# A change to a kernel

A Trainium2 kernel in raw Bass. Each change is traced through the code before it is run; then its result is given, and at the end why.

## The inputs

From the reference program:

~~~python
D_MODEL = 1024
BATCH = 1
SEQ = 256
DEPTH = 1
HEAD_DIM = 64
GRID_W = 64
NA_HEADS = 8
NA_WIN_ROWS = 8
NA_WIN_COLS = 16
NA_QCOL_BLOCK = 16
NA_KCOL_BLOCK = NA_QCOL_BLOCK + NA_WIN_COLS
DIL_CONFIGS = ((128, 1), (512, 4), (2048, 16))
DIL_HEADS_PER_GROUP = 4
DIL_N_GROUPS = len(DIL_CONFIGS)
DIL_QBLOCK = 64
ROT_DIM = HEAD_DIM // 4
ROPE_THETA = 500000.0
NA_WIDTH = NA_HEADS * HEAD_DIM
DIL_WIDTH = DIL_N_GROUPS * DIL_HEADS_PER_GROUP * HEAD_DIM
DIL_OUT_WIDTH = DIL_HEADS_PER_GROUP * HEAD_DIM
IN_WIDTH = 3 * NA_WIDTH + 3 * DIL_WIDTH + 2 * D_MODEL
PEER_HEADS = 8
PEER_NKEYS = 128
PEER_NEXPERTS = PEER_NKEYS * PEER_NKEYS
PEER_QDIM = 256
PEER_TOPK = 16
PEER_CHUNK = 256
PLE_DIM = 256
RMS_EPS = 1e-6
N_META = 16
EPS = 1e-6
SB_HEADS = 8
SB_HEAD_DIM = D_MODEL // 16
SB_WIDTH = SB_HEADS * SB_HEAD_DIM
SB_BLOCK = 128
GLA_HEADS = 4
GLA_DV = D_MODEL // 8
GLA_DK = GLA_DV // 2
GLA_WIDTH = GLA_HEADS * GLA_DV
GLA_KW = GLA_HEADS * GLA_DK
GLA_GATE_RANK = 16
def setup_inputs(seed=0):
    out = dict(first_inputs(seed))
    for name, value in second_inputs(seed + 1).items():
        if name != "x":
            out[name + "_2"] = value
    return out
def setup_inputs(seed=0):
    import zlib
    import numpy as np
    out = dict(_drawn_inputs(seed))
    spreads = {}
    factors = {'qk_norm_dil': 2.736,
     'norm_ple': 3.172,
     'b_gate_up_2': 2.716,
     'sb_norm_g_2': 9.507,
     'gla_norm_g_2': 16.177,
     'norm2_g_2': 9.083,
     'norm_f_g_2': 8.279}
    for name, (base, spread) in spreads.items():
        noise = np.random.default_rng([zlib.crc32(name.encode()), seed]).standard_normal(out[name].shape)
        drawn = base * np.exp(spread * noise) if base else spread * noise
        out[name] = jnp.asarray(drawn.astype(out[name].dtype))
    for name, factor in factors.items():
        out[name] = (out[name] * factor).astype(out[name].dtype)
    return out
~~~

## The kernel

This version passes the check below. Parts that the changes do not touch are left out, as marked.

~~~python
from contextlib import ExitStack
import numpy as np
import concourse.bass as bass
from concourse import mybir
F32 = mybir.dt.float32
U32 = mybir.dt.uint32
ALU = mybir.AluOpType
ACT = mybir.ActivationFunctionType
AX = mybir.AxisListType
P = 128
D = 1024
DC = D // P
TILES = 2
SEQ = TILES * P
EPS = 1e-6
NEG = -1e30
META = 16
HEAD = 64
NA_HEADS = 8
DIL_GROUPS, DIL_SLOTS = 3, 4
DIL_HEADS = DIL_GROUPS * DIL_SLOTS
GRID_W, GRID_ROWS = 64, SEQ // 64
# ... lines 23 to 25 left out
QK_HEADS = 2 * NA_HEADS + 2 * DIL_HEADS
PAIRS = QK_HEADS // 2
V_COLS = (NA_HEADS + DIL_HEADS) * HEAD
# ... lines 29 to 37 left out
RING = 8
ITERS = SLOTS // RING
DVE_SLOTS = (3, 7)
PE_SLOTS = tuple(s for s in range(RING) if s not in DVE_SLOTS)
PHASES = 4
PAIR_HEADS = 2
PICKS = PEER_HEADS // PAIR_HEADS
PICK_ITERS = ITERS // PICKS
WSLOTS = 4
UNIT = 2048
# ... lines 48 to 53 stand in the diff
N_LOADS = N_FIRST + TILES * N_TILE
_at = 0
CONST = {}
for _name, _n in (("ident", P), ("decay", (LEVELS + 2) * P), ("pairs", LEVELS * P), ("later", P), ("ones", P),
                  ("causal", P), ("causal_neg", P), ("iota", TOPK), ("rope", TILES * 2 * ROT_HALF),
                  ("na_cols", GRID_W), ("decay_meta", META)):
    CONST[_name] = (_at, _at + _n)
    _at += _n
N_CONST = _at
def constants():
# ... lines 64 to 73 left out
        half = 1 << (level - 1)
# ... lines 75 to 89 left out
    angle = np.arange(SEQ, dtype=np.float32)[:, None] * freq.astype(np.float32)[None]
# ... lines 91 to 103 left out
def build(nc, a, out):
    ctx = ExitStack()
    with ctx:
        def sb(name, shape, dt=F32):
            return ctx.enter_context(nc.sbuf_tensor(name, [P, *shape], dt))
        sems = {}
        def sem(name):
            if name not in sems:
                sems[name] = ctx.enter_context(nc.semaphore(name))
            return sems[name]
        ring = sb("ring", [RING, 2 * D])
# ... lines 115 to 118 left out
        X = sb("X", [TILES, D])
        hn = sb("hn", [TILES, D])
# ... lines 121 to 137 left out
        dot = sb("dot", [RING])
# ... lines 139 to 143 left out
        hstat = sb("hstat", [2, QK_HEADS])
        amax = sb("amax", [16])
        asum = sb("asum", [TILES, 16])
# ... lines 147 to 163 left out
        qkT = cut(flat, 0, PAIRS, SEQ)
        val = cut(flat, 5120, TILES, V_COLS)
        sig = cut(flat, 7680, TILES, 2 * D)
# ... lines 167 to 170 left out
        raw = cut(work, 0, TILES, QK_HEADS * HEAD)
        sq = cut(work, 5120, 512)
        qk_gain = cut(work, 6400, 4, HEAD)
        rot = cut(work, 5632, 4, 2 * DIL_HEADS * ROT_HALF)
        prob = [hn[:, b, 0:768] for b in range(2)]
        probT = cut(work, 5632, 2, 768)
# ... lines 177 to 186 left out
        ple_gate = cut(work, 0, D)
# ... lines 188 to 206 left out
        acc = ctx.enter_context(nc.psum_tensor("acc", [P, 2, 512], F32))
        bank = [ctx.enter_context(nc.psum_tensor(f"bank{b}", [P, 512], F32)) for b in range(BANKS + 1)]
        job = {}
        turns = {"short": 0, "out": 0}
        def place(name):
            assert name not in job, name
            if name[0] in ("stick_o", "gla_o"):
                b, turn = OUT_BANK, turns["out"]
                turns["out"] += 1
            else:
                b, turn = turns["short"] % BANKS, turns["short"] // BANKS
                turns["short"] += 1
            job[name] = (b, turn)
            return bank[b]
        def filled(eng, name):
            b, turn = job[name]
            eng.wait_ge(sem(f"bank_filled{b}"), turn + 1)
            return bank[b]
        def drained(eng, name):
            b, turn = job[name]
# ... lines 227 to 232 stand in the diff
        norm_no = {n: i for i, n in enumerate(NORMS)}
        GAIN_COL = {"mix": 0, "meta": 2, "ple": 1, "n1": 2}
        GAIN_ROW = {"ffn": 0, "n2": 1, "f": 2}
        def key_rows(k):
            return META if k == 0 else P
        def stick_tmp(k):
            return silu[0:META, :] if k == 0 else sb_tmp[:, k - 1, :]
        def norm_place(name):
            if name == "meta":
                return None, meta_x[0:META, :], meta_h[0:META, :], slice(0, META), META
            t = int(name[-1])
            return t, X[:, t, :], hn[:, t, :], slice(META + t * P, META + (t + 1) * P), P
# ... lines 245 to 267 left out
        def plan(phase, steps):
            for turn, names in steps.items():
                PLAN[phase].setdefault(turn, []).extend(names)
# ... lines 271 to 289 left out
        def _(pe):
            units = [0]
            def unit():
                n = units[0]
                units[0] += 1
                pe.wait_ge(sem(f"weights_in{n % WSLOTS}"), 16 * (n // WSLOTS + 1))
                return wring[:, n % WSLOTS, :]
            def begun(ins):
                ins.then_inc(sem("unit_begun"), 1)
            def open_bank(name):
                b = place(name)
                n, turn = job[name]
                if turn:
                    pe.wait_ge(sem(f"bank_drained{n}"), turn)
                return b
            def fill(ins, name):
                ins.then_inc(sem(f"bank_filled{job[name][0]}"), 1)
            def turn_rows(name, src, rows, chunks=DC):
                for half in range(-(-chunks // 4)):
                    b = open_bank((name, half))
                    n = min(4, chunks - 4 * half)
                    for i in range(n):
                        c = 4 * half + i
                        ins = nc.tensor.transpose(b[:, i * rows:(i + 1) * rows], src[:, c * P:(c + 1) * P],
                                                  ident[0:rows, 0:rows])
                    fill(ins, (name, half))
            def norm(name):
                _, _, rows, _, n = norm_place(name)
                pe.wait_ge(sem("rows_normed"), norm_no[name] + 1)
                turn_rows(name, rows, n)
            def to_rows(b, lo, w, cols, n_cols=256, rows=None, first=None):
                m = cols.stop - cols.start
                wv = w.rearrange("p (c n) -> p c n", c=DC)
                for c in range(DC):
                    ins = nc.tensor.matmul(b[0:m, lo:lo + n_cols], hT[:, c, cols], wv[:, c, :],
                                           start=(c == 0), stop=(c == DC - 1))
                    if c == 0 and first:
                        begun(ins)
                return ins
            def to_cols(b, w, cols, first=True, at=0):
                m = cols.stop - cols.start
                wv = w.rearrange("p (c n) -> p c n", c=DC)
                for ct in range(2):
                    for c in range(DC):
                        ins = nc.tensor.matmul(b[:, at + ct * m:at + (ct + 1) * m], wv[:, c, ct * P:(ct + 1) * P],
                                               hT[:, c, cols], start=(c == 0), stop=(c == DC - 1))
                        if first and ct == 0 and c == 0:
                            begun(ins)
                return ins
            tile_cols = [slice(META + t * P, META + (t + 1) * P) for t in range(TILES)]
            both = slice(META, META + SEQ)
            pe.wait_ge(sem("const_in"), 16)
            norm("mix0")
            norm("mix1")
# ... lines 344 to 408 stand in the diff
            for t in range(TILES):
                drained(pe, (("attnT", t), 1))
            for half in range(2):
                w = unit().rearrange("p (c n) -> p c n", c=4)
                for t in range(TILES):
                    b = open_bank(("na", half, t))
                    for c in range(4):
                        ins = nc.tensor.matmul(b[:, :], hT[:, c, tile_cols[t]], w[:, c, :], start=(c == 0), stop=(c == 3))
                        if c == 0 and t == 0:
                            begun(ins)
                    fill(ins, ("na", half, t))
            w = unit().rearrange("p (c n) -> p c n", c=2)
            for half in range(2):
                for t in range(TILES):
                    b = open_bank(("dil", half, t))
                    for c in range(2):
                        ins = nc.tensor.matmul(b[:, :], hT[:, 4 + c, tile_cols[t]], w[:, c, half * 512:(half + 1) * 512],
# ... lines 426 to 428 left out
                    fill(ins, ("dil", half, t))
            for t in range(TILES):
                pe.wait_ge(sem("merged"), t + 1)
                turn_rows(("mergedT", t), hn[:, t, :], P)
            for t in range(TILES):
                drained(pe, (("mergedT", t), 1))
            def project_out(name, tiles):
                for u in range(N_OUT):
                    w = unit()
                    for t in tiles:
                        if u % 2 == 0:
                            open_bank((name, u // 2, t))
                        b = bank[job[(name, u // 2, t)][0]]
                        ins = to_rows(b, 256 * (u % 2), w, tile_cols[t], first=(t == tiles[0]))
                        if u % 2:
                            fill(ins, (name, u // 2, t))
# ... lines 445 to 447 left out
            for t in range(TILES):
                drained(pe, (f"ffn{t}", 1))
            def query1(g):
                for h in (2 * g, 2 * g + 1):
                    fill(to_cols(open_bank(("query1", h)), unit(), both), ("query1", h))
                drained(pe, ("query1", 2 * g + 1))
# ... lines 454 to 467 left out
            def pick_keys(phase, g):
                if phase >= 2 and g == 0:
                    drained(pe, ("query2", phase - 2, 1))
# ... lines 471 to 474 left out
            def norm_cols(name):
                norm(name)
                drained(pe, (name, 1))
# ... lines 478 to 512 left out
            def gate_up(t):
                drained(pe, ("lr", t))
# ... lines 515 to 542 left out
            def stick_scores(t, hg):
                if hg == 0:
                    drained(pe, ("sbq", t))
                    drained(pe, ("sbk", t, 1))
# ... lines 547 to 568 left out
            def stick_out(t, hg):
                kbs = key_blocks(t)
                out_bank = open_bank(("stick_o", t)) if hg == 0 else bank[OUT_BANK]
                drained(pe, ("sbv", t))
                if t == 0:
                    drained(pe, ("sbv", "meta"))
                for k in range(len(kbs)):
                    drained(pe, ("stick_w", t, hg, k))
# ... lines 577 to 586 left out
            def gla_start(t):
                if t == 0:
                    drained(pe, ("gv", "meta"))
# ... lines 590 to 600 left out
                    drained(pe, "klast_meta")
# ... lines 602 to 606 left out
            def gla_decay(t, dt):
                if dt == 0:
                    pe.wait_ge(sem("log_decay"), t + 1)
                    drained(pe, ("gk", t))
# ... lines 611 to 616 left out
            def gla_heads(t, dt):
                out_bank = bank[OUT_BANK]
                if dt == 0:
                    open_bank(("gla_o", t))
                    drained(pe, ("gv", t))
                    drained(pe, "state0" if t else "state_meta")
# ... lines 623 to 649 left out
            def gla_end(t):
                if t == 0:
                    drained(pe, ("klast", t, 1))
# ... lines 653 to 657 left out
            def mixed_cols(t):
                pe.wait_ge(sem("mixed"), t + 1)
                turn_rows(("mixedT", t), hn[:, t, :], P)
                drained(pe, (("mixedT", t), 1))
# ... lines 662 to 681 left out
            for phase in range(PHASES):
                pe.wait_ge(sem("x_ready"), PHASE_OPEN[phase])
                if phase == 0:
                    pe.wait_ge(sem("attn_ready"), 2)
                for half in range(2):
                    nc.tensor.matmul(acc[:, half, :], zeros, decay[:, 0:512], start=True, stop=False)
                for steps, lo, hi in segments(phase):
                    background(steps)
                    with pe.Fori(phase * ITERS + lo, phase * ITERS + hi) as it:
                        for n, s in enumerate(PE_SLOTS):
                            pe.wait_ge(sem("diag_ready"), it * len(PE_SLOTS) + n + 1)
# ... lines 693 to 701 left out
        def _(pool):
            nc.gpsimd.memset(fence[:, :], 0.0).then_inc(sem("fence_set"), 1)
            pool.wait_ge(sem("fence_set"), 1)
            def gather(table, tile, it, i, s):
                nc.gpsimd.tensor_copy(slot_idx[:, s:s + 1], eidx[:, tile, bass.ds(i * RING + s, 1)]).then_inc(sem("idx_copied"), 1)
                pool.wait_ge(sem("idx_copied"), it * RING + s + 1)
                nc.gpsimd.tensor_tensor(fence[:, :], fence[:, :], fence[:, :], ALU.add)
                nc.gpsimd.indirect_dma_start(
                    out=ring[:, s, :], out_offset=None, in_=table,
                    in_offset=bass.IndirectOffsetOnAxis(ap=slot_idx[:, s:s + 1], axis=0)).then_inc(sem(f"row_in{s}"), 16)
            for phase in range(PHASES):
                tile = PHASE_TILE[phase]
                table = a["experts1"] if phase < 2 else a["experts2"]
                for g in range(PICKS):
                    pool.wait_ge(sem("experts_picked"), phase * PICKS + g + 1)
                    first = g * PICK_ITERS
                    if phase == 0 and g == 0:
# ... lines 719 to 721 left out
                        first = 1
# ... lines 723 to 728 left out
        def _(sp):
            sp.dma_start(X[:, 0, :], a["x"][0:P, :]).then_inc(sem("x_in"), 16)
            sp.dma_start(X[:, 1, :], a["x"][P:SEQ, :]).then_inc(sem("x_in"), 16)
# ... lines 732 to 747 left out
            for t in range(TILES):
                sp.wait_ge(sem("rows_normed"), norm_no[f"f{t}"] + 1)
                sp.dma_start(out[t * P:(t + 1) * P, :], hn[:, t, :]).then_inc(sem("out_written"), 16)
            sp.wait_ge(sem("out_written"), 32)
        @block.scalar
        def _(act):
# ... lines 754 to 760 left out
            def step(ins):
                after(mark(ins))
            def drain(ins, name):
                s, _ = drain_sem(name)
                ins.then_inc(s, 1)
# ... lines 766 to 776 left out
            assert SMALL_IN == 16 * len(small)
            def inv_rms(v, width, last=None):
                step(nc.scalar.activation(v, v, ACT.Ln, scale=1.0 / width, bias=EPS))
                ins = nc.scalar.activation(v, v, ACT.Exp, scale=-0.5)
                if last:
                    ins.then_inc(sem(last), 1)
                else:
                    step(ins)
            def norm(name):
# ... lines 786 to 789 left out
                elif name == "meta":
# ... lines 791 to 794 left out
                step(nc.scalar.activation(rows, x, ACT.Square, accum_out=v))
                inv_rms(v, D, "inv_rms")
            def norm_cols(name):
                if name[:-1] in ("ffn", "n2"):
                    turned(name, norm_place(name)[3])
            def turned(name, cols, chunks=DC):
                for half in range(-(-chunks // 4)):
                    b = filled(act, (name, half))
                    n = min(4, chunks - 4 * half)
                    drain(nc.scalar.copy(hT[:, 4 * half:4 * half + n, cols],
                                         b[:, 0:n * P].rearrange("p (c t) -> p c t", c=n)), (name, half))
# ... lines 806 to 852 stand in the diff
                turned(("mergedT", t), tile_cols[t])
            for name in ("ffn0", "ffn1"):
                norm(name)
                norm_cols(name)
            def next_gain(row, last):
                act.wait_ge(sem("rows_normed"), norm_no[last] + 1)
                act.dma_start(gain[:, :, :], a["gain"][row:row + 1].partition_broadcast(P)).then_inc(sem("next_gain_in"), 16)
            next_gain(1, "ffn1")
            def query1(g):
                for h in (2 * g, 2 * g + 1):
                    b = filled(act, ("query1", h))
                    drain(nc.scalar.copy(qpT[:, 2 * h:2 * h + 2, :], b[:, :].rearrange("p (c t) -> p c t", c=2)), ("query1", h))
            def pick(phase, g):
                act.wait_ge(sem("top_shifted"), PICKS * phase + g + 1)
                nc.scalar.activation(tk["exp"], tk["exp"], ACT.Exp).then_inc(sem("top_exp"), 1)
            query1(0)
            pick(0, 0)
            def ple_gate_(t, half):
                b = filled(act, ("ple_gate", t, half))
                drain(nc.scalar.activation(ple_gate[:, half * 512:(half + 1) * 512], b[:, :], ACT.Sigmoid), ("ple_gate", t, half))
            def log_sigmoid(name, rows, dst, signal):
                b = filled(act, name)
                step(nc.scalar.activation(dst, b[0:rows, 0:256], ACT.Abs))
                step(nc.scalar.activation(dst, dst, ACT.Exp, scale=-1.0))
                nc.scalar.activation(dst, dst, ACT.Ln, bias=1.0).then_inc(sem(signal), 1)
            def new_cols(t):
                return (0, META + P) if t == 0 else (META + P, P)
            def sbk_(t):
                at, n = new_cols(t)
                for i in range(2):
                    b = filled(act, ("sbk", t, i))
                    drain(nc.scalar.copy(sbk[:, 2 * i:2 * i + 2, at:at + n],
                                         b[:, 0:2 * n].rearrange("p (c t) -> p c t", c=2)), ("sbk", t, i))
            def sbq_(t):
                b = filled(act, ("sbq", t))
                drain(nc.scalar.mul(sbq, b[:, :].rearrange("p (c t) -> p c t", c=4), HEAD ** -0.5), ("sbq", t))
            def low_rank(t):
# ... lines 890 to 892 left out
                drain(nc.scalar.copy(lrT[0:RANK, META + P - n:META + P], b[0:RANK, 0:n]), ("lr", t))
            def gla_keys(t):
                _, n = new_cols(t)
                b = filled(act, ("gk", t))
                drain(nc.scalar.copy(gkT[:, :, META + P - n:META + P], b[:, 0:2 * n].rearrange("p (c t) -> p c t", c=2)), ("gk", t))
                b = filled(act, ("gq", t))
                drain(nc.scalar.mul(gqT, b[:, 0:2 * P].rearrange("p (c t) -> p c t", c=2), GLA_DK ** -0.5), ("gq", t))
# ... lines 900 to 903 left out
            def token_rows(name, t, dst, dst_meta):
                b = filled(act, (name, t))
                drain(nc.scalar.copy(dst, b[:, :]), (name, t))
                if t == 0:
                    b = filled(act, (name, "meta"))
                    drain(nc.scalar.copy(dst_meta, b[0:META, :]), (name, "meta"))
# ... lines 910 to 913 left out
            def gr(t):
                b = filled(act, ("gr", t))
                nc.scalar.activation(silu, b[:, :], ACT.Sigmoid).then_inc(sem("gr_sigmoid"), 1)
            def stick_scores(t, hg):
# ... lines 918 to 927 left out
                for k in reversed(range(nkb)):
                    after(done[k])
                    nc.scalar.activation(stick_tmp(k), stick_tmp(k), ACT.Ln, bias=1.0).then_inc(sem("stick_soft"), 1)
            def stick_sums(t, hg):
                if hg:
                    act.wait_ge(sem("stick_half"), t + 1)
                for k in reversed(range(t + 2)):
                    n = META if k == 0 else P
                    b = filled(act, ("stick_w", t, hg, k))
                    drain(nc.scalar.activation(sb_a[0:n, k, :], b[0:n, :], ACT.Exp), ("stick_w", t, hg, k))
            def gla_start(t):
                if t == 0:
                    b = filled(act, "decay_meta")
                    drain(nc.scalar.activation(klm, b[:, 0:2 * META].rearrange("p (c t) -> p c t", c=2), ACT.Exp), "decay_meta")
                    b = filled(act, "klast_meta")
                    drain(nc.scalar.copy(klast[0:META, :, :], b[0:META, 0:2 * P].rearrange("p (c t) -> p c t", c=2)), "klast_meta")
            def gla_decay(t, dt):
                if dt:
                    act.wait_ge(sem("gla_qk"), 2 * t + 1)
                for i in range(3):
                    n = min(512, (LEVELS + 2) * P - 512 * i)
                    b = filled(act, ("decay", t, dt, i))
                    drain(nc.scalar.activation(expd[:, 512 * i:512 * i + n], b[:, 0:n], ACT.Exp), ("decay", t, dt, i))
            def gla_heads(t, dt):
                if t == 0:
# ... lines 953 to 955 left out
                    drain(nc.scalar.copy(klast[:, dt, :], b[:, 0:P]), ("klast", t, dt))
# ... lines 957 to 962 left out
            def query2(t, i):
                b = filled(act, ("query2", t, i))
                drain(nc.scalar.copy(query2T[:, 4 * i:4 * i + 4, :], b[:, :].rearrange("p (c t) -> p c t", c=4)), ("query2", t, i))
# ... lines 966 to 976 left out
            for phase in range(PHASES):
                for steps, lo, hi in segments(phase):
                    background(steps)
                    with act.Fori(phase * ITERS + lo, phase * ITERS + hi) as it:
                        for s in range(RING):
                            act.wait_ge(sem("dots"), it * RING + s + 1)
                            nc.scalar.activation(act_dot[:, s:s + 1], dot[:, s:s + 1], ACT.Gelu).then_inc(sem("gelu"), 1)
            norm("f1")
        @block.vector
        def _(dve):
# ... lines 987 to 993 left out
            def step(ins):
                after(mark(ins))
            def drain(ins, name):
                s, n = drain_sem(name)
                ins.then_inc(s, 1)
                dve.wait_ge(s, n)
            def norm(name):
# ... lines 1001 to 1004 left out
                if kind in GAIN_ROW:
# ... lines 1006 to 1009 left out
                    ins = nc.vector.scalar_tensor_tensor(out=rows, in0=x, scalar=stat[0:n, k:k + 1],
                                                         in1=gain[:, 0, :], op0=ALU.mult, op1=ALU.mult)
                    ins.then_inc(sem("rows_normed"), 1)
                    return
                nc.vector.tensor_scalar(rows, x, stat[0:n, k:k + 1], None, ALU.mult).then_inc(sem("rows_normed"), 1)
            def norm_cols(name):
# ... lines 1016 to 1022 left out
                for half in range(2):
                    b = filled(dve, (name, half))
                    drain(nc.vector.tensor_tensor(hT[:, 4 * half:4 * half + 4, cols],
                                                  b[:, 0:4 * n].rearrange("p (c t) -> p c t", c=4),
                                                  g[:, 4 * half:4 * half + 4].unsqueeze(2).to_broadcast([P, 4, n]), ALU.mult), (name, half))
            dve.wait_ge(sem("const_in"), 16)
            for name in ("mix0", "mix1", "meta"):
                norm(name)
                norm_cols(name)
# ... lines 1032 to 1048 stand in the diff
                step(nc.vector.tensor_tensor(r, r, hstat[:, t, :].unsqueeze(2).to_broadcast([P, QK_HEADS, HEAD]), ALU.mult))
                at = 0
                for k, heads in enumerate((NA_HEADS, NA_HEADS, DIL_HEADS, DIL_HEADS)):
                    v = r[:, at:at + heads, :]
                    step(nc.vector.tensor_tensor(v, v, qk_gain[:, k, :].unsqueeze(1).to_broadcast([P, heads, HEAD]), ALU.mult))
                    at += heads
                x1 = r[:, 2 * NA_HEADS:, 0:ROT_HALF]
                x2 = r[:, 2 * NA_HEADS:, ROT_HALF:2 * ROT_HALF]
                rope = cst("rope")[:, t * 2 * ROT_HALF:(t + 1) * 2 * ROT_HALF]
                cos, sin = [rope[:, k * ROT_HALF:(k + 1) * ROT_HALF].unsqueeze(1).to_broadcast([P, 2 * DIL_HEADS, ROT_HALF]) for k in range(2)]
                p = [rot[:, k, :].rearrange("p (h d) -> p h d", d=ROT_HALF) for k in range(4)]
                for dst, u, v in ((p[0], x1, cos), (p[1], x2, sin), (p[2], x2, cos), (p[3], x1, sin)):
                    step(nc.vector.tensor_tensor(dst, u, v, ALU.mult))
                step(nc.vector.tensor_tensor(x1, p[0], p[1], ALU.subtract))
                nc.vector.tensor_tensor(x2, p[2], p[3], ALU.add).then_inc(sem("qk_ready"), 1)
            for t in range(TILES):
                for u in range(8):
                    n = 8 * t + u
                    if n >= 2:
                        filled(dve, (("probT", (n - 2) // 8, (n - 2) % 8), 0 if (n - 2) % 8 < 4 else 1))
                    p = prob[n % 2]
                    m = amax[:, 2 * (n % 2):2 * (n % 2) + 2]
                    if u < 4:
                        b = filled(dve, ("score", t, u, 0))
                        j = 2 - 2 * t
                        pv = p[:, 0:512].rearrange("p (h k) -> p h k", h=2)
                        drain(nc.vector.scalar_tensor_tensor(out=pv, in0=b[:, :].rearrange("p (h k) -> p h k", h=2), scalar=HEAD ** -0.5,
                                                             in1=na_bias[:, na_head(u, 0):na_head(u, 1) + 1:2, j * GRID_W:(j + 4) * GRID_W],
                                                             op0=ALU.mult, op1=ALU.add), ("score", t, u, 0))
                        nc.vector.tensor_reduce(m, pv, AX.X, ALU.max, negate=True).then_inc(sem("score_max"), 1)
                    else:
                        for half in range(2):
                            w = 512 if half == 0 else 256
                            c = slice(512 * half, 512 * half + w)
                            b = filled(dve, ("score", t, u, half))
                            drain(nc.vector.scalar_tensor_tensor(out=p[:, c], in0=b[:, 0:w], scalar=HEAD ** -0.5, in1=dil_mask[:, t, c],
                                                                 op0=ALU.mult, op1=ALU.add), ("score", t, u, half))
                        nc.vector.tensor_reduce(m[:, 0:1], p, AX.X, ALU.max, negate=True).then_inc(sem("score_max"), 1)
                dve.wait_ge(sem("weighed"), 8 * (t + 1))
                step(nc.vector.reciprocal(arec[:, 0:12], asum[:, t, 0:12]))
                step(nc.vector.tensor_tensor(attn[t][:, 0:512].rearrange("p (h d) -> p h d", d=HEAD),
                                             acc[:, 0, :].rearrange("p (h d) -> p h d", d=HEAD),
                                             arec[:, 0:8].unsqueeze(2).to_broadcast([P, 8, HEAD]), ALU.mult))
# ... lines 1092 to 1094 left out
                ins.then_inc(sem("attn_ready"), 1)
            for half in range(2):
                c = slice(512 * half, 512 * half + 512)
                for t in range(TILES):
                    b = filled(dve, ("na", half, t))
                    drain(nc.vector.tensor_tensor(hn[:, t, c], sig[:, t, c], b[:, :], ALU.mult), ("na", half, t))
            for half in range(2):
                c = slice(512 * half, 512 * half + 512)
                for t in range(TILES):
                    b = filled(dve, ("dil", half, t))
                    g = sig[:, t, D + 512 * half:D + 512 * half + 512]
                    drain(nc.vector.tensor_tensor(g, g, b[:, :], ALU.mult), ("dil", half, t))
# ... lines 1107 to 1109 left out
            for half in range(2):
                for t in range(TILES):
                    c = slice(512 * half, 512 * half + 512)
                    b = filled(dve, ("out1", half, t))
                    drain(nc.vector.tensor_tensor(X[:, t, c], X[:, t, c], b[:, :], ALU.add), ("out1", half, t))
                    if half:
                        nc.vector.tensor_copy(amax[:, 12:13], X[:, t, 0:1]).then_inc(sem("x_ready"), 1)
# ... lines 1117 to 1119 left out
            def top16(sources, last_read=None):
# ... lines 1121 to 1126 left out
                for k, (src, gone, v, i) in enumerate(sources):
                    ins = nc.vector.match_replace(gone, v[:, 0:8], src, -3.0e38)
                    if last_read and last_read[k]:
                        drain(ins, last_read[k])
# ... lines 1131 to 1146 left out
            def pick(phase, g):
# ... lines 1148 to 1184 left out
                nc.vector.tensor_tensor(pairs_of(gates[:, t, here]), tk["exp"],
                                        top_sum.unsqueeze(2).to_broadcast([P, PAIR_HEADS, TOPK]), ALU.mult).then_inc(sem("experts_picked"), 1)
# ... lines 1187 to 1189 left out
            def ple_up(t):
                for half in range(2):
                    c = slice(512 * half, 512 * half + 512)
                    drained(dve, ("ple_gate", t, half))
                    b = filled(dve, ("ple", t, half))
                    drain(nc.vector.tensor_tensor(ple_gate[:, c], ple_gate[:, c], b[:, :], ALU.mult), ("ple", t, half))
                nc.vector.tensor_tensor(X[:, t, :], X[:, t, :], ple_gate, ALU.add).then_inc(sem("x_ready"), 1)
            def log_sigmoid(name, rows, dst, signal):
                b, _ = job[name]
                z = bank[b]
                drain(nc.vector.scalar_tensor_tensor(out=dst, in0=z[0:rows, 0:256], scalar=0.0, in1=dst, op0=ALU.min, op1=ALU.subtract), name)
                nc.vector.tensor_scalar(dst, dst, 1.0 / GLA_TAU, None, ALU.mult).then_inc(sem(signal), 1)
# ... lines 1202 to 1210 left out
            def gr(t):
                dve.wait_ge(sem("gr_sigmoid"), t + 1)
                b, _ = job[("gr", t)]
                drain(nc.vector.tensor_tensor(silu, silu, bank[b][:, :], ALU.mult), ("gr", t))
            def stick_log(t, hg):
                nkb = t + 2
                for k in reversed(range(nkb)):
# ... lines 1218 to 1224 left out
                    drain(nc.vector.scalar_tensor_tensor(out=lv, in0=b[0:n, :], scalar=0.0, in1=tmp, op0=ALU.max, op1=ALU.add), ("stick_z", t, hg, k))
# ... lines 1226 to 1235 left out
            def attention_sums(name, t, half):
                b = filled(dve, (name, t))
                drain(nc.vector.tensor_copy(hn[:, t, 512 * half:512 * half + 512], b[:, :]), (name, t))
            def gla_start(t):
                if t == 0:
                    drained(dve, "decay_meta")
                    nc.vector.tensor_tensor(klm, klm, gkT[:, :, 0:META], ALU.mult).then_inc(sem("key_meta"), 1)
                    b = filled(dve, "state_meta")
                    for h in range(GLA_HEADS):
# ... lines 1245 to 1248 left out
                        else:
                            drain(ins, "state_meta")
            def gla_qk(t, dt):
                for i in range(3):
                    drained(dve, ("decay", t, dt, i))
# ... lines 1254 to 1263 left out
            def gla_heads(t, dt):
                for h in (2 * dt, 2 * dt + 1):
                    if h:
                        dve.wait_ge(sem("gla_weights"), GLA_HEADS * t + h)
                    for half in range(2):
                        b = filled(dve, ("gla_a", t, h, half))
                        ls = slice(4 * half, 4 * half + 4)
                        drain(nc.vector.tensor_tensor(gla_a[:, ls, :], b[:, :].rearrange("p (l t) -> p l t", l=4), pairs[:, ls, :], ALU.mult),
# ... lines 1272 to 1274 left out
            def gla_end(t):
                attention_sums("gla_o", t, 1)
                if t == 0:
                    b = filled(dve, "state0")
                    for h in range(GLA_HEADS):
                        e = HEAD * (h % 2)
                        ins = nc.vector.scalar_tensor_tensor(out=state[e:e + HEAD, h // 2, :], in0=state[e:e + HEAD, h // 2, :],
                                                             scalar=arec[e:e + HEAD, h // 2:h // 2 + 1], in1=b[e:e + HEAD, h * P:(h + 1) * P],
                                                             op0=ALU.mult, op1=ALU.add)
                        if h < GLA_HEADS - 1:
                            step(ins)
                        else:
                            drain(ins, "state0")
            def mixed_rows(t):
                for k, heads in enumerate((SB_HEADS, GLA_HEADS)):
                    o = hn[:, t, 512 * k:512 * k + 512]
                    step(nc.vector.tensor_tensor(sq2, o, o, ALU.mult))
                    ins = nc.vector.tensor_reduce(hstat[:, k, 0:heads], sq2.rearrange("p (h d) -> p h d", h=heads), AX.X, ALU.add)
                    if k == 0:
                        step(ins)
# ... lines 1295 to 1297 left out
                for k, (heads, w) in enumerate(((SB_HEADS, HEAD), (GLA_HEADS, GLA_DV))):
                    o = hn[:, t, 512 * k:512 * k + 512]
                    ov = o.rearrange("p (h d) -> p h d", h=heads)
                    step(nc.vector.tensor_tensor(ov, ov, hstat[:, k, 0:heads].unsqueeze(2).to_broadcast([P, heads, w]), ALU.mult))
                    step(nc.vector.tensor_tensor(o, o, head_gain[:, k, :], ALU.mult))
                o = hn[:, t, 512:D]
                nc.vector.tensor_tensor(o, o, silu, ALU.mult).then_inc(sem("mixed"), 1)
            def out2(t, half):
# ... lines 1306 to 1308 left out
                drain(nc.vector.tensor_tensor(X[:, t, c], X[:, t, c], b[:, :], ALU.add), name)
                if half:
                    nc.vector.tensor_copy(amax[:, 12:13], X[:, t, 0:1]).then_inc(sem("x_ready"), 1)
# ... lines 1312 to 1316 left out
                     "mixed_rows": mixed_rows, "out2": out2, "final": final}
            def background(steps):
                for name, *where in steps:
                    if name in STEPS:
                        STEPS[name](*where)
            for phase in range(PHASES):
                t = PHASE_TILE[phase]
                for steps, lo, hi in segments(phase):
# ... lines 1325 to 1335 stand in the diff
                                nc.vector.tensor_scalar(diag[:, s, :], ident, act_dot[:, s:s + 1], gate,
                                                        ALU.mult, ALU.mult).then_inc(sem("diag_ready"), 1)
                            else:
                                n = DVE_SLOTS.index(s)
                                nc.vector.tensor_tensor(weight[:, n:n + 1], act_dot[:, s:s + 1], gate, ALU.mult).then_inc(sem("weight_ready"), 1)
# ... lines 1341 to 1346 stand in the diff
                nc.vector.tensor_tensor(rows, rows, acc[:, :, :], ALU.add).then_inc(sem("x_ready"), 1)
            norm("f1")
SMALL_IN = 16 * 7
STICK_BASE = [0, 4]
def units_of(w, width=256):
    n = w.shape[1]
    return [np.ascontiguousarray(w[:, c:c + width].reshape(w.shape[0] // P, P, width).transpose(1, 0, 2)).reshape(P, -1)
            for c in range(0, n, width)]
def layout(i):
# ... lines 1356 to 1366 left out
    assert len(units) == N_UNITS and all(u.shape == (P, UNIT) for u in units)
    qc = np.arange(P) % GRID_W
    half = np.arange(P) // GRID_W
    rows = np.arange(6)[None, :, None] + 5 - half[:, None, None]
    cols = np.clip(np.arange(GRID_W)[None, None] - qc[:, None, None] + NA_WIN_COLS - 1, 0, 2 * NA_WIN_COLS - 2)
    bias = i["na_rel_bias"][0][:, rows, cols].transpose(1, 0, 2, 3)
# ... lines 1373 to 1375 left out
    return {
# ... lines 1377 to 1381 left out
        "na_bias": bias.reshape(P, NA_HEADS, 6 * GRID_W),
# ... lines 1383 to 1388 left out
        "pT": i["p"][0, 0].T.reshape(2, P, SEQ).transpose(1, 0, 2),
# ... lines 1390 to 1404 left out
~~~

## The check

Each version is built for the chip and then run in the instruction-level simulator with its race detector on. The run must end, and the outputs must be finite and agree with the reference within bounds. A version can fail by a data race, a semaphore race, a deadlock, NaN or inf, wrong values, a read of memory that it has not written, or a refusal by the build. The simulator fills memory that was never written with NaN and refuses most reads of bytes that still belong to an earlier tile.

## Change 1, to the kernel above

~~~diff
--- before.py
+++ after.py
@@ -48,6 +48,9 @@
 BANKS = 5
 OUT_BANK = BANKS
 N_IN, N_BRANCH, N_OUT, N_Q1 = 23, 3, 4, 8
+N_GATES = 8
+ATT_UNITS = 4 + DIL_SLOTS
+assert TILES * ATT_UNITS == 2 * N_GATES
 N_FIRST = N_IN + N_BRANCH + N_OUT + N_Q1
 N_TILE = 4 + 1 + 12 + 4 + 4
 N_UNITS = N_FIRST + N_TILE
@@ -227,6 +230,8 @@
             eng.wait_ge(sem(f"bank_drained{b}"), turn + 1)
         def drain_sem(name):
             return sem(f"bank_drained{job[name][0]}"), job[name][1] + 1
+        def in_block(u):
+            return divmod(u if u < N_IN - N_GATES else u + 1, 2)
         def na_head(u, i):
             return 4 * (u // 2) + u % 2 + 2 * i
         NORMS = ["mix0", "mix1", "meta", "ffn0", "ffn1", "ple0", "n10", "n20", "ple1", "n11", "n21", "f0", "f1"]
@@ -344,65 +349,69 @@
             norm("meta")
             for t in range(TILES):
                 drained(pe, (f"mix{t}", 1))
-            for u in range(N_IN):
+            def project_in(u):
                 w = unit()
-                blk, side = divmod(u if u < N_IN - 8 else u + 1, 2)
+                blk, side = in_block(u)
                 for t in range(TILES):
                     name = ("in", blk, t)
                     if side == 0:
                         open_bank(name)
                     ins = to_rows(bank[job[name][0]], 256 * side, w, tile_cols[t], first=(t == 0))
-                    if side or u == N_IN - 9:
+                    if side or u == N_IN - N_GATES - 1:
                         fill(ins, name)
+            for u in range(N_IN - N_GATES):
+                project_in(u)
             for t in range(TILES):
                 pe.wait_ge(sem("qk_ready"), t + 1)
                 turn_rows(("qkT", t), raw[:, t, :], P, PAIRS)
             for t in range(TILES):
                 drained(pe, (("qkT", t), 4))
-            for t in range(TILES):
+            def scores(n):
+                t, u = divmod(n, ATT_UNITS)
                 q_cols = slice(t * P, (t + 1) * P)
-                def scores(u):
-                    for i in range(2 if u < 4 else 3):
+                for i in range(2 if u < 4 else 3):
+                    if u < 4:
+                        qh, kh = na_head(u, i), NA_HEADS + na_head(u, i)
+                    else:
+                        qh = 2 * NA_HEADS + i * DIL_SLOTS + u - 4
+                        kh = qh + DIL_HEADS
+                    if i % 2 == 0:
+                        b = open_bank(("score", t, u, i // 2))
+                    e = HEAD * (qh % 2)
+                    ins = nc.tensor.matmul(b[:, (i % 2) * SEQ:(i % 2 + 1) * SEQ], qkT[e:e + HEAD, qh // 2, q_cols],
+                                           qkT[e:e + HEAD, kh // 2, :], start=True, stop=True)
+                    if i == 1 or (u >= 4 and i == 2):
+                        fill(ins, ("score", t, u, i // 2))
+            def weigh(n):
+                t, u = divmod(n, ATT_UNITS)
+                pe.wait_ge(sem("prob_ready"), n + 1)
+                turn_rows(("probT", t, u), prob[n % 2], P, 4 if u < 4 else 6)
+                drained(pe, (("probT", t, u), 0 if u < 4 else 1))
+                if n == 0:
+                    drained(pe, ("in", 7, 1))
+                if n == ATT_UNITS:
+                    pe.wait_ge(sem("attn_ready"), 1)
+                pt = probT[:, n % 2, :]
+                for i in range(2 if u < 4 else 1):
+                    blocks = 2 if u < 4 else 6
+                    for k in range(blocks):
                         if u < 4:
-                            qh, kh = na_head(u, i), NA_HEADS + na_head(u, i)
+                            h = na_head(u, i)
+                            o, col = acc[:, 0, h * HEAD:(h + 1) * HEAD], h * HEAD
+                            p = pt[:, (2 * i + k) * P:(2 * i + k + 1) * P]
                         else:
-                            qh = 2 * NA_HEADS + i * DIL_SLOTS + u - 4
-                            kh = qh + DIL_HEADS
-                        if i % 2 == 0:
-                            b = open_bank(("score", t, u, i // 2))
-                        e = HEAD * (qh % 2)
-                        ins = nc.tensor.matmul(b[:, (i % 2) * SEQ:(i % 2 + 1) * SEQ], qkT[e:e + HEAD, qh // 2, q_cols],
-                                               qkT[e:e + HEAD, kh // 2, :], start=True, stop=True)
-                        if i == 1 or (u >= 4 and i == 2):
-                            fill(ins, ("score", t, u, i // 2))
-                def weigh(u):
-                    n = t * 8 + u
-                    pe.wait_ge(sem("prob_ready"), n + 1)
-                    turn_rows(("probT", t, u), prob[n % 2], P, 4 if u < 4 else 6)
-                    drained(pe, (("probT", t, u), 0 if u < 4 else 1))
-                    if n in (0, 8):
-                        drained(pe, ("in", 7, 1))
-                        if n:
-                            pe.wait_ge(sem("attn_ready"), 1)
-                    pt = probT[:, n % 2, :]
-                    for i in range(2 if u < 4 else 1):
-                        blocks = 2 if u < 4 else 6
-                        for k in range(blocks):
-                            if u < 4:
-                                h = na_head(u, i)
-                                o, col = acc[:, 0, h * HEAD:(h + 1) * HEAD], h * HEAD
-                                p = pt[:, (2 * i + k) * P:(2 * i + k + 1) * P]
-                            else:
-                                o = acc[:, 1, (u - 4) * HEAD:(u - 3) * HEAD]
-                                col = (NA_HEADS + (k // 2) * DIL_SLOTS + u - 4) * HEAD
-                                p = pt[:, k * P:(k + 1) * P]
-                            ins = nc.tensor.matmul(o, p, val[:, k % 2, col:col + HEAD], start=(k == 0), stop=(k == blocks - 1))
-                    ins.then_inc(sem("weighed"), 1)
-                scores(0)
-                for u in range(8):
-                    if u + 1 < 8:
-                        scores(u + 1)
-                    weigh(u)
+                            o = acc[:, 1, (u - 4) * HEAD:(u - 3) * HEAD]
+                            col = (NA_HEADS + (k // 2) * DIL_SLOTS + u - 4) * HEAD
+                            p = pt[:, k * P:(k + 1) * P]
+                        ins = nc.tensor.matmul(o, p, val[:, k % 2, col:col + HEAD], start=(k == 0), stop=(k == blocks - 1))
+                ins.then_inc(sem("weighed"), 1)
+            scores(0)
+            for n in range(TILES * ATT_UNITS):
+                if n + 1 < TILES * ATT_UNITS:
+                    scores(n + 1)
+                if n % 2 == 0:
+                    project_in(N_IN - N_GATES + n // 2)
+                weigh(n)
             for t in range(TILES):
                 pe.wait_ge(sem("attn_ready"), t + 1)
                 turn_rows(("attnT", t), attn[t], P, 6)
@@ -806,47 +815,52 @@
             tile_cols = [slice(META + t * P, META + (t + 1) * P) for t in range(TILES)]
             for name in ("mix0", "mix1", "meta"):
                 norm(name)
-            for blk in range(12):
+            for blk in range(5):
                 for t in range(TILES):
-                    if blk < 5:
-                        b = filled(act, ("in", blk, t))
-                        if blk or t:
-                            act.wait_ge(sem("squares_summed"), 2 * blk + t)
-                        step(nc.scalar.activation(sq, b[:, :], ACT.Square))
-                        drain(nc.scalar.copy(raw[:, t, blk * 512:(blk + 1) * 512], b[:, :]), ("in", blk, t))
-                    elif blk >= 8:
-                        b = filled(act, ("in", blk, t))
-                        drain(nc.scalar.activation(sig[:, t, (blk - 8) * 512:(blk - 7) * 512], b[:, :], ACT.Sigmoid), ("in", blk, t))
+                    b = filled(act, ("in", blk, t))
+                    if blk or t:
+                        act.wait_ge(sem("squares_summed"), 2 * blk + t)
+                    step(nc.scalar.activation(sq, b[:, :], ACT.Square))
+                    drain(nc.scalar.copy(raw[:, t, blk * 512:(blk + 1) * 512], b[:, :]), ("in", blk, t))
             for t in range(TILES):
                 act.wait_ge(sem("squares_summed"), 10)
                 inv_rms(hstat[:, t, :], HEAD, "qk_inv_rms")
+            for blk in range(5, 8):
+                n = 512 if blk < 7 else 256
+                for t in range(TILES):
+                    b = filled(act, ("in", blk, t))
+                    drain(nc.scalar.copy(val[:, t, (blk - 5) * 512:(blk - 5) * 512 + n], b[:, 0:n]), ("in", blk, t))
             for t in range(TILES):
                 for j in range(5):
                     b = filled(act, (("qkT", t), j))
                     drain(nc.scalar.copy(qkT[:, 4 * j:4 * j + 4, t * P:(t + 1) * P],
                                          b[:, :].rearrange("p (c t) -> p c t", c=4)), (("qkT", t), j))
-            for t in range(TILES):
-                for u in range(8):
-                    n = 8 * t + u
-                    act.wait_ge(sem("score_max"), n + 1)
-                    p = prob[n % 2]
-                    if u < 4:
-                        for i in range(2):
-                            v = p[:, i * SEQ:(i + 1) * SEQ]
-                            ins = nc.scalar.activation(v, v, ACT.Exp, bias=amax[:, 2 * (n % 2) + i:2 * (n % 2) + i + 1],
-                                                       accum_out=asum[:, t, na_head(u, i):na_head(u, i) + 1])
-                            if i == 0:
-                                step(ins)
-                    else:
-                        ins = nc.scalar.activation(p, p, ACT.Exp, bias=amax[:, 2 * (n % 2):2 * (n % 2) + 1],
-                                                   accum_out=asum[:, t, 4 + u:5 + u])
-                    ins.then_inc(sem("prob_ready"), 1)
-                    for half in range(1 if u < 4 else 2):
-                        b = filled(act, (("probT", t, u), half))
-                        if half == 0 and n >= 2:
-                            act.wait_ge(sem("weighed"), n - 1)
-                        w = 512 if half == 0 else 256
-                        drain(nc.scalar.copy(probT[:, n % 2, 512 * half:512 * half + w], b[:, 0:w]), (("probT", t, u), half))
+            for n in range(TILES * ATT_UNITS):
+                t, u = divmod(n, ATT_UNITS)
+                act.wait_ge(sem("score_max"), n + 1)
+                p = prob[n % 2]
+                if u < 4:
+                    for i in range(2):
+                        v = p[:, i * SEQ:(i + 1) * SEQ]
+                        ins = nc.scalar.activation(v, v, ACT.Exp, bias=amax[:, 2 * (n % 2) + i:2 * (n % 2) + i + 1],
+                                                   accum_out=asum[:, t, na_head(u, i):na_head(u, i) + 1])
+                        if i == 0:
+                            step(ins)
+                else:
+                    ins = nc.scalar.activation(p, p, ACT.Exp, bias=amax[:, 2 * (n % 2):2 * (n % 2) + 1],
+                                               accum_out=asum[:, t, 4 + u:5 + u])
+                ins.then_inc(sem("prob_ready"), 1)
+                for half in range(1 if u < 4 else 2):
+                    b = filled(act, (("probT", t, u), half))
+                    if half == 0 and n >= 2:
+                        act.wait_ge(sem("weighed"), n - 1)
+                    w = 512 if half == 0 else 256
+                    drain(nc.scalar.copy(probT[:, n % 2, 512 * half:512 * half + w], b[:, 0:w]), (("probT", t, u), half))
+                if n % 4 == 2:
+                    blk = 8 + n // 4
+                    for g in range(TILES):
+                        b = filled(act, ("in", blk, g))
+                        drain(nc.scalar.activation(sig[:, g, (blk - 8) * 512:(blk - 7) * 512], b[:, :], ACT.Sigmoid), ("in", blk, g))
             for t in range(TILES):
                 turned(("attnT", t), tile_cols[t], 6)
             for t in range(TILES):
@@ -1032,17 +1046,11 @@
             dve.wait_ge(sem("masks_in"), 32)
             bias = na_bias.rearrange("p h (j k) -> p (h j) k", k=GRID_W)
             step(nc.vector.tensor_tensor(bias, bias, cst("na_cols").unsqueeze(1).to_broadcast([P, NA_HEADS * 6, GRID_W]), ALU.add))
-            for blk in range(8):
+            for blk in range(5):
                 for t in range(TILES):
-                    if blk < 5:
-                        b_, turn = job[("in", blk, t)]
-                        dve.wait_ge(sem(f"bank_drained{b_}"), turn + 1)
-                        nc.vector.tensor_reduce(hstat[:, t, 8 * blk:8 * blk + 8], sq.rearrange("p (h d) -> p h d", d=HEAD),
-                                                AX.X, ALU.add).then_inc(sem("squares_summed"), 1)
-                    else:
-                        n = 512 if blk < 7 else 256
-                        b = filled(dve, ("in", blk, t))
-                        drain(nc.vector.tensor_copy(val[:, t, (blk - 5) * 512:(blk - 5) * 512 + n], b[:, 0:n]), ("in", blk, t))
+                    drained(dve, ("in", blk, t))
+                    nc.vector.tensor_reduce(hstat[:, t, 8 * blk:8 * blk + 8], sq.rearrange("p (h d) -> p h d", d=HEAD),
+                                            AX.X, ALU.add).then_inc(sem("squares_summed"), 1)
             for t in range(TILES):
                 dve.wait_ge(sem("qk_inv_rms"), t + 1)
                 r = raw[:, t, :].rearrange("p (h d) -> p h d", d=HEAD)
@@ -1325,11 +1333,7 @@
                     background(steps)
                     with dve.Fori(lo, hi) as i:
                         it = i + phase * ITERS
-                        for s in range(RING):
-                            dve.wait_ge(sem(f"row_in{s}"), (it + 1) * 16)
-                            u = ring[:, s, 0:D]
-                            nc.vector.tensor_tensor_reduce(out=u, in0=u, in1=hn[:, t, :], scale=1.0, scalar=0.0, op0=ALU.mult, op1=ALU.add,
-                                                           accum_out=dot[:, s:s + 1]).then_inc(sem("dots"), 1)
+                        def finish(s):
                             dve.wait_ge(sem("gelu"), it * RING + s + 1)
                             gate = gates[:, t, bass.ds(i * RING + s, 1)]
                             if s in PE_SLOTS:
@@ -1341,6 +1345,14 @@
                                 dve.wait_ge(sem("weight_ready"), it * len(DVE_SLOTS) + n + 1)
                                 nc.vector.scalar_tensor_tensor(out=X[:, t, :], in0=ring[:, s, D:], scalar=weight[:, n:n + 1], in1=X[:, t, :],
                                                                op0=ALU.mult, op1=ALU.add).then_inc(sem("slot_free_dve"), 1)
+                        for s in range(RING):
+                            dve.wait_ge(sem(f"row_in{s}"), (it + 1) * 16)
+                            u = ring[:, s, 0:D]
+                            nc.vector.tensor_tensor_reduce(out=u, in0=u, in1=hn[:, t, :], scale=1.0, scalar=0.0, op0=ALU.mult, op1=ALU.add,
+                                                           accum_out=dot[:, s:s + 1]).then_inc(sem("dots"), 1)
+                            if s:
+                                finish(s - 1)
+                        finish(RING - 1)
                 dve.wait_ge(sem("peer_sum"), phase + 1)
                 dve.wait_ge(sem("slot_free_dve"), (phase + 1) * ITERS * len(DVE_SLOTS))
                 rows = X[:, t, :].rearrange("p (h d) -> p h d", h=2)
~~~

### Trace

1. The hunks, in order.
 - Constants: `N_GATES = 8`, `ATT_UNITS = 4 + DIL_SLOTS` = 8, and an assert that 2 * 8 == 2 * 8.
 - `in_block(u)`: maps a weight unit to a block and a side.
 - PE: the input projection becomes `project_in(u)`. Units 0..14 run before attention. Units 15..22 (blocks 8..11, the gates) run inside the attention loop, one at each even `n`. `scores` and `weigh` take a flat `n` over 0..15. This touches the short banks, `bank_filled`, `bank_drained` and `wring`.
 - ACT: takes over the `val` copies of blocks 5..7. The sigmoids of block `8 + n // 4` move to `n % 4 == 2`.
 - DVE: loses the `val` copies; `drained(dve, ...)` replaces an inline wait.
 - DVE, expert loop: the second half of each slot becomes `finish(s)`, run one slot late.

2. Constants. 16 == 16, so the assert holds. With N_IN = 23, `N_IN - N_GATES` is 15. `in_block(14)` = divmod(14, 2) = (7, 0), `in_block(15)` = divmod(16, 2) = (8, 0), `in_block(16)` = (8, 1), and `in_block(22)` = divmod(23, 2) = (11, 1). Unit 14 is filled alone by `u == N_IN - N_GATES - 1`. The mapping is the old one.

3. Are the weight units still taken in streaming order? `unit()` counts calls. Units 0..14 come first, then 15 + n // 2 at n = 0, 2, ..., 14, which is 15..22. Attention takes no other units, and "na" follows. The order of `wring` slots and of `unit_begun` is unchanged.

4. Early blocks: can PE, ACT and DVE get stuck before attention? ACT drains blocks 0..4, each square after the first waiting `squares_summed` at `2 * blk + t`. DVE increments that once per (blk, t) after the bank drain, 10 in all. ACT then waits for 10, runs `inv_rms` and copies blocks 5..7. PE may stall on banks until those copies, but the copies need only fills that PE makes in that order. DVE needs only `qk_inv_rms`, which comes before the copies. This part advances.

5. `val` before its readers. ACT writes 512, 512 and 256 columns, with source and destination of equal width. PE waits `drained(pe, ("in", 7, 1))` at n == 0, which is ACT's last `val` copy, and ScalarE's queue is strict FIFO by the Trainium skill's PSUM page. ACT also issues the `val` copies before the qkT copies whose drains PE awaits. The reads of `val` in `weigh` are covered.

6. Is `hT` still the normed input when units 15..22 read it? The printed writers after `norm_cols` are the `turned(("attnT", t), ...)` copies, issued by ACT after its loop over n. They need attnT fills, which PE makes after its own attention loop. `prob` lives in `hn`, not in `hT`. No overwrite.

7. Bank rotation during attention. `place` gives every name other than "stick_o" and "gla_o" the bank `turns["short"] % BANKS`, with BANKS = 5, and `open_bank` makes PE wait `bank_drained{n}` to reach `turn`, meaning every earlier tenant of that bank has been drained. The question is whether a bank held half filled can come round again. A gate block opens two banks at side 0 (`if side == 0: open_bank(name)` for t = 0 and 1) and fills them only at side 1 (`if side or ...: fill(ins, name)`), two trips of n later.

8. First trips by hand, calling the short index of score 0 k. For u < 4, `scores` opens one bank (`i % 2 == 0` holds only at i = 0), and `turn_rows` with 4 chunks opens one.
 - before the loop: `scores(0)` takes k.
 - n = 0: `scores(1)` takes k+1; `project_in(15)`, side 0, takes k+2 for ("in", 8, 0) and k+3 for ("in", 8, 1), with no fill; `weigh(0)` takes k+4.
 - n = 1: `scores(2)` takes k+5; no projection; `weigh(1)` takes k+6.
 - n = 2: `scores(3)` takes k+7, which is the bank of k+2 modulo 5, that of ("in", 8, 0).

9. The wait at k+7. If ("in", 8, 0) has turn T on its bank, ("score", 0, 3, 0) has turn T+1, and PE runs `pe.wait_ge(sem(f"bank_drained{n}"), turn)` for T+1. The count stands at T once the tenants before the gate have drained. The (T+1)th increment can come only from draining ("in", 8, 0). Its one drain is ACT's sigmoid at n == 2, after `filled(act, ("in", blk, g))`, which needs `bank_filled` at T+1. That increment is attached to the last matmul of `project_in(16)`, which stands in the PE stream after `scores(3)` in the same trip.

10. Can anything else raise that count? `drain` increments once for each named job, and every earlier job on the bank is already in T. Other engines cannot pass by: ACT at n = 2 needs `filled` for the sigmoid, and DVE soon needs the score of unit 3. PE's own order puts the wait before the fill, so PE waits on itself. In the code before, both sides of a block were projected with no other bank opening between them, so no held bank came round.

11. Do the earlier trips reach that point? At n = 0, `weigh(0)` needs `prob_ready` 1: DVE processes score 0 and ACT takes the exponential. The drain of probT 0 lets the `val` products run. At n = 1 the bank of k+5 is k, score 0's bank, drained by DVE. The bank of k+6 is k+1, score 1's bank, also drained by DVE. Both clear, so PE arrives at `scores(3)`.

12. Remaining places. `attn_ready` at n == ATT_UNITS is waited before tile 1's first product into `acc`; `scores(8)` issued earlier writes only a short bank, so that move is ordered. DVE's `finish(s - 1)` waits `gelu` at `it * RING + s`, which ACT gives after dot s-1, already issued; `finish(RING - 1)` closes the trip, so `dot[:, s]` is rewritten only after its GELU has been waited for. The `diag` waits are partly in left-out lines. No fault is found there in the printed lines.

13. Weighing. One fault stands: at n = 2 the fourth score asks for the bank of a half-written gate block whose second half PE issues later. It follows from program order alone and holds on every schedule, and nothing certain is met earlier. The run should stop with PE waiting on `bank_drained`, followed by ACT and DVE.

Verdict before the run: it deadlocks (chance of passing: 3 in 100).

### Result

The version deadlocked.

~~~text
DeadlockException: Deadlock detected!
simulate(): machine quiescent with 42 timeline(s) still parked — deadlock:
  core 0 I-13022: parked on SemWait { wait: SyncWait { sync_type: semaphore, id: 111, ant_name: Some("unit_begun"), wait_mode: sem_ge_reg, wait_value: None, wait_reg: Some("SP_tmp_6335") }, receive_overhead_ns: 0 }
  core 0 I-3853: parked on SemWait { wait: SyncWait { sync_type: semaphore, id: 140, ant_name: Some("experts_picked"), wait_mode: sem_ge_imm, wait_value: Some(1), wait_reg: None }, receive_overhead_ns: 8 }
  core 0 I-460: parked on SemWait { wait: SyncWait { sync_type: semaphore, id: 115, ant_name: Some("bank_drained4"), wait_mode: sem_ge_imm, wait_value: Some(7), wait_reg: None }, receive_overhead_ns: 29 }
[cut]
~~~

## Trying a fix

Steps 8 and 9 found this: the parked wait for 7 on bank_drained4 (likely PE's; the cut message names no engine) is ("score", 0, 3, 0), short index 39, behind ("in", 8, 0), index 34. The repair must put both sides before one weigh, in the trip of ACT's sigmoid.

~~~diff
--- before.py
+++ after.py
@@ -410,6 +410,7 @@
                 if n + 1 < TILES * ATT_UNITS:
                     scores(n + 1)
-                if n % 2 == 0:
-                    project_in(N_IN - N_GATES + n // 2)
+                if n % 4 == 2:
+                    for side in range(2):
+                        project_in(N_IN - N_GATES + 2 * (n // 4) + side)
                 weigh(n)
             for t in range(TILES):
~~~

Trips 2, 6, 10 and 14 now issue units 15 to 22 in pairs, so a gate bank is filled before any later open_bank. Its next tenant comes five openings later, in trip n + 1 or later, while ACT drains the gates at n after probT n, needing nothing further from PE. Unit order stands. The remaining risk is a fault hidden until now, such as aliasing in left-out lines or the delayed finish; the printed ordering covers both. Chance of passing: 88 in 100.

The patched version passed the check.

The run confirms the repair in the simulator; the patched version was not run on a chip. It cures the fault, giving up the spread of one gate unit per even `n`. "a gate bank is filled before any later open_bank" is false: side 0 opens tile 1's bank before tile 0's fill. "must" is too strong: one bank, fill and drain per gate unit would also serve. "the printed ordering covers both" is too strong as well: printed lines cannot rule out aliasing in left-out lines, and only the passing run speaks for those.

## Why change 1 failed

A rotating bank can be written again only after its earlier tenant is drained, and that drain needs a fill. When the fill stands behind the new request on the same engine, the engine waits on itself. Before the change, both sides of a block were projected with no other block's bank, score or transpose opened between them.

The order is read from PE's program, so a chip would hang too (not run): the Trainium skill on debugging hangs names unsatisfiable semaphore waits as a cause.

The trace in hindsight. The forecast of a deadlock was right, and steps 7 to 10 decided it. Step 9 is wrong in one detail: the `bank_filled` increment of ("in", 8, 0) is attached to the last matmul of tile 0 in `project_in(16)`, not to the last matmul of that call, which belongs to tile 1; it still stands after `scores(3)`, so the argument is unchanged. Step 10 leaves out an earlier wait: at n = 2 ACT stops first at the fill of probT 2, which `weigh(2)` makes after `scores(3)`, and does not reach the sigmoid's wait. Step 6 is wrong to name the attnT copies as the only printed later writers of `hT`; the mergedT copies and later norms write it too, but later still. Step 12 rested partly on left-out `diag` lines; it named no second fault. The patched version keeps the same `finish` code, which settles that doubt for the simulator. It likewise keeps ACT's `val` copies, covered in steps 4 and 5.

To carry over. When work that opens a rotating PSUM bank in one step and fills it in a later one is interleaved with other openings, count the openings between open and fill against the number of banks, and check that no wait for that bank's drain precedes, on the same engine, the fill or any other work that the draining engine awaits before that drain.
